# A change to a kernel

A Trainium2 kernel in raw Bass. Each change is traced through the code before it is run; then its result is given, and at the end why.

## The inputs

From the reference program:

~~~python
D_MODEL = 1024
BATCH = 1
SEQ = 256
DEPTH = 1
CTX_LEN = 256
GRID_W = 64
EPS = 1e-6
N_MOD = 6
GDN_HEADS = 8
GDN_HEAD_DIM = 128
GDN_WIDTH = GDN_HEADS * GDN_HEAD_DIM
GDN_CHUNK = 64
CONV_SIZE = 3
GLA_HEADS = 4
GLA_KEY_DIM = D_MODEL // 2
GLA_VALUE_DIM = D_MODEL
GLA_DK = GLA_KEY_DIM // GLA_HEADS
GLA_DV = GLA_VALUE_DIM // GLA_HEADS
GLA_GATE_RANK = 16
GLA_GATE_NORMALIZER = 16.0
GLA_CHUNK = 64
N_EXPERTS = 32
TOP_K = 4
D_EXPERT = D_MODEL
SWIGLU_LIMIT = 7.0
SWIGLU_ALPHA = 1.702
MOE_BLOCK = 128
IN_SPLITS = (GDN_WIDTH, GDN_WIDTH, GDN_WIDTH, GDN_WIDTH, 2 * GDN_HEADS, 2 * GDN_HEADS,
             GLA_KEY_DIM, GLA_KEY_DIM, GLA_VALUE_DIM, GLA_VALUE_DIM, 2 * GLA_GATE_RANK, 2 * D_MODEL)
D_IN = 4 * GDN_WIDTH + 4 * GDN_HEADS + 2 * GLA_KEY_DIM + 2 * GLA_VALUE_DIM + 2 * GLA_GATE_RANK + 2 * D_MODEL
F32 = jnp.float32
_first_inputs = first_inputs
_narrow_inputs = first_inputs
D_MIX = D_MODEL
N_HEADS_A = 8
HEAD_DIM_A = 64
Q_BLOCK = 128
N_HEADS_B = 8
def setup_inputs(seed=0):
    out = dict(first_inputs(seed))
    for name, value in second_inputs(seed + 1).items():
        if name != "x":
            out[name + "_2"] = value
    return out
def setup_inputs(seed=0):
    import zlib
    import numpy as np
    out = dict(_drawn_inputs(seed))
    spreads = {}
    factors = {'q_lat_norm_2': 4.714, 'conv_b_2': 6.953}
    for name, (base, spread) in spreads.items():
        noise = np.random.default_rng([zlib.crc32(name.encode()), seed]).standard_normal(out[name].shape)
        drawn = base * np.exp(spread * noise) if base else spread * noise
        out[name] = __import__('jax').numpy.asarray(drawn.astype(out[name].dtype))
    for name, factor in factors.items():
        out[name] = (out[name] * factor).astype(out[name].dtype)
    return out
~~~

## The kernel

This version passes the check below. Parts that the changes do not touch are left out, as marked.

~~~python
import math
from contextlib import ExitStack
import numpy as np
import concourse.bass as bass
from concourse import mybir
P = 128
D = 1024
KT = D // P
L = 256
NTILE = 2 * L // P
EPS = 1e-6
NMOD = 6
# ... lines 13 to 18 left out
NE = 32
# ... lines 20 to 22 left out
GU_UNITS = KT // 2
# ... lines 24 to 28 left out
HALF = 4
# ... lines 30 to 39 left out
class Chain:
    def __init__(self, eng, sem, base=0):
        self.eng, self.sem, self.n = eng, sem, base
    def __call__(self, ins, n=1):
        ins.then_inc(self.sem, n)
        self.n += n
        self.eng.wait_ge(self.sem, self.n)
        return ins
# ... lines 48 to 58 left out
    def sb(self, name, shape, dt=F32):
        return self.ctx.enter_context(self.nc.sbuf_tensor(self.stage + name, shape, dt))
    def ps(self, name, shape, dt=F32):
        return self.ctx.enter_context(self.nc.psum_tensor(self.stage + name, shape, dt))
    def sem(self, name):
        self.used.append(self.nc.alloc_semaphore(name=self.stage + name))
        return self.used[-1]
    def sems(self, name, n):
        return [self.sem(f"{name}{i}") for i in range(n)]
def wide(ap, n):
    return ap.rearrange("p (o x) -> p o x", o=1).to_broadcast([ap.shape[0], n, ap.shape[1]])
# ... lines 70 to 76 left out
        self.A, self.S = A, S
# ... lines 78 to 127 left out
def mix_in_stage(nc, A, C, S):
# ... lines 129 to 132 left out
    with Scope(nc, "mix_in_") as s:
# ... lines 134 to 141 left out
        ss, rstd = s.sb("ss", [P, NTILE]), s.sb("rstd", [P, NTILE])
# ... lines 143 to 153 left out
        bias, back, parts = s.sb("bias", [P, 768]), s.sb("bias_back", [P, 768]), s.sb("bias_parts", [P, 3, 768], BF16)
# ... lines 155 to 157 left out
        junk = S.pq[:].rearrange("p a b -> p (a b)")[:, 0:D]
# ... lines 159 to 161 left out
        s_cc, s_c, s_z, s_const, s_x, s_gb, s_w, s_w2 = (s.sem("cond_in"), s.sem("cond_silu"), s.sem("cond_zero"), s.sem("tables_in"),
# ... lines 163 to 165 left out
        s_col, s_ss, s_rv, s_rs, s_xn = s.sem("columns"), s.sem("squares"), s.sem("mean_square"), s.sem("rstd"), s.sem("xn")
        s_tr, s_xt, s_ab, s_ht, s_hc = s.sem("x_turned"), s.sem("x_copied"), s.sem("affine"), s.sem("hT_latent"), s.sem("hT_context")
# ... lines 168 to 172 left out
        TURN = {k: (i % 2, i // 2) for i, k in enumerate(USES)}
        COL_READY = {4: 1, 5: 1, 6: 1, 7: 1, 10: 2, 11: 2}
        SPREAD_READY = {8: "b4", 9: "b5"}
        def take_pm(pe, k):
            b, turn = TURN[k]
# ... lines 178 to 180 left out
        def see_pm(eng, k):
            b, turn = TURN[k]
            eng.wait_ge(s_full[b], turn + 1)
            return pm[b]
        def copied_pm(eng, k):
            b, turn = TURN[k]
# ... lines 187 to 196 left out
        with nc.Block() as block:
# ... lines 198 to 257 left out
            def _(act):
# ... lines 259 to 265 left out
                def turned(t):
                    for h in range(2):
                        act.wait_ge(s_tr, 2 * ((t + 2) % NTILE) + h + 1)
                        act.activation(S.hT[:, 4 * h:4 * h + 4, t * P:(t + 1) * P],
                                       pj[:, t % 2, h, :].rearrange("p (k n) -> p k n", k=4), ACT.Copy).then_inc(s_xt, 1)
# ... lines 271 to 302 left out
                for k in range(KT):
                    act.activation(S.hT[:, k, 0:L], S.hT[:, k, 0:L], ACT.Identity, scale=a1[:, 1, k:k + 1],
                                   bias=mcol[:, k, 1:2]).then_inc(s_hc, 1)
# ... lines 306 to 352 left out
            def _(pe):
# ... lines 354 to 378 left out
                def turn(t):
                    pe.wait_ge(s_xn, (t + 2) % NTILE + 1)
                    for h in range(2):
                        if t < 2:
                            pe.wait_ge(s_xt, 2 * t + h + 1)
                        for k in range(4):
                            i = pe.transpose(pj[:, t % 2, h, k * P:(k + 1) * P], xc[:, t, (4 * h + k) * P:(4 * h + k + 1) * P], C.ident)
                        i.then_inc(s_tr, 1)
# ... lines 387 to 588 left out
def delta_scan_stage(nc, A, C, S):
# ... lines 590 to 624 left out
    TURN = {u: (i % RING, i // RING) for i, u in enumerate(USES)}
    assert len(TURN) == len(USES)
    with Scope(nc, "delta_scan_") as s:
# ... lines 628 to 652 left out
        bank = [s.ps(f"bank{b}", [P, HALF, P]) for b in range(RING)]
# ... lines 654 to 660 left out
        s_x0, s_z = s.sem("x_start"), s.sem("tl_zeroed")
        s_bs, s_bl, s_sub, s_xs = s.sems("m_stored", 2), s.sem("m_in"), s.sems("column", 2), s.sems("x_stored", 2)
        s_x1, s_x2, s_x3 = s.sems("x_first_in", 2), s.sems("x_second_in", 2), s.sems("x_rest_in", 2)
        s_qr, s_qe, s_qg, s_eg, s_s = s.sems("q_rows_in", 2), s.sems("q_decay", 2), s.sems("qg_done", 2), s.sem("end_decay"), s.sem("state_done")
        def flat(b):
            return bank[b][:].rearrange("p h n -> p (h n)")
        def take(eng, u):
            b, turn = TURN[u]
# ... lines 669 to 671 left out
        def see(eng, u):
            b, turn = TURN[u]
            eng.wait_ge(full[b], turn + 1)
            return bank[b]
        def copied(eng, u):
            b, turn = TURN[u]
# ... lines 678 to 703 left out
        with nc.Block() as block:
# ... lines 705 to 747 left out
            def _(act):
# ... lines 749 to 809 left out
                for n in range(NTILE):
                    for i, (d, g) in enumerate(BATCH):
# ... lines 812 to 815 left out
                        if n < NTILE - 1:
                            for h in range(HALF):
                                m = act.activation(vns[i][:, h, :], b[:, h, :], ACT.Copy,
                                                   scale=S.tokq[:, d, tile(d, n), 3, HALF * g + h:HALF * g + h + 1])
# ... lines 820 to 825 left out
            def _(g):
                def mask(t):
# ... lines 828 to 937 left out
                            m.then_inc(freesem(("ks", n, d, g)), 1)
# ... lines 939 to 960 left out
            def _(pe):
                fill = lambda f: S.fill.multiply(pe, f, fbank[f % 2])
                def turn(kind, src, t, g):
                    b = take(pe, (kind, t, g))
                    for h in range(HALF):
                        m = pe.transpose(b[:, h, :], src[:, HALF * g + h, t * P:(t + 1) * P], C.ident)
                    m.then_inc(fullsem((kind, t, g)), 1)
# ... lines 968 to 1065 left out
                for n in range(NTILE):
                    if n:
                        for i, (d, g) in enumerate(BATCH):
# ... lines 1069 to 1073 left out
                            m.then_inc(fullsem(("ks", n, d, g)), 1)
# ... lines 1075 to 1101 left out
def linear_attention_stage(nc, A, C, S):
# ... lines 1103 to 1119 left out
    TURN = {u: (i % RING, i // RING) for i, u in enumerate(USES)}
    with Scope(nc, "linear_") as s:
# ... lines 1122 to 1146 left out
        bank = [s.ps(f"bank{b}", [P, 4, P]) for b in range(RING)]
        fbank = [s.ps(f"fill_bank{b}", [P, 2 * L]) for b in range(2)]
        full, free = s.sems("bank_full", RING), s.sems("bank_free", RING)
        s_in, s_tab, s_x = s.sem("gate_w_in"), s.sem("tables_in"), s.sem("projections_in")
        s_z, s_w, s_ln, s_l, s_gt, s_gc, s_rest, s_gl = (s.sems(n, 2) for n in (
            "z_biased", "exp_abs", "softplus", "log_gate", "tile_sums", "chunk_sums", "exponent", "end_decay"))
        s_ex, s_m = s.sems("exped", 2), s.sems("scaled", 2)
        s_zero, s_sum = s.sem("cleared"), s.sem("att_summed")
        def flat(u):
            return bank[TURN[u][0]][:].rearrange("p a n -> p (a n)")
        def take(eng, u):
            b, turn = TURN[u]
            if turn:
                eng.wait_ge(free[b], turn)
            return bank[b]
        def see(eng, u):
            b, turn = TURN[u]
            eng.wait_ge(full[b], turn + 1)
            return bank[b]
        def copied(eng, u):
            b, turn = TURN[u]
            eng.wait_ge(free[b], turn + 1)
# ... lines 1169 to 1172 left out
        with nc.Block() as block:
            @block.sync
            def _(sp):
# ... lines 1176 to 1178 left out
                sp.dma_start(sm[:], A.scan_masks[:, 0:2]).then_inc(s_tab, 16)
                sp.dma_start(smc[:], A.scan_masks[:, 2:4, L:2 * L]).then_inc(s_tab, 16)
                sp.dma_start(gq[:], A.fill_latent[0:NH].rearrange("c p n -> p c n")).then_inc(s_x, 16)
                sp.dma_start(gk[:], A.fill_whole[0:NH].rearrange("c p n -> p c n")).then_inc(s_x, 16)
                sp.dma_start(pick[:], A.pick_masks).then_inc(s_tab, 16)
# ... lines 1184 to 1196 left out
            def _(pe):
# ... lines 1198 to 1210 left out
                for t in range(NTILE):
                    if t == NTILE - 1:
                        fill(F0 + 5)
                    for u in range(2):
                        b = take(pe, ("v", t, u))
                        for j in range(4):
                            m = pe.transpose(b[:, j, :], vt(t, 4 * u + j), C.ident)
# ... lines 1218 to 1220 left out
                for d in d2:
                    pe.wait_ge(s_m[d], 2)
                    for n in range(STEPS):
                        b = take(pe, ("k", d, n))
                        t = tile(d, n)
                        for h in range(NH):
                            m = pe.transpose(b[:, h, :], w[d][:, h, t * P:(t + 1) * P], C.ident)
# ... lines 1228 to 1240 left out
                for d in d2:
                    for c, (kk, qq) in enumerate(((ka[d], qa[d]), (kc[d], qc[d]))):
                        pe.wait_ge(s_m[d], 4 + 2 * c)
# ... lines 1244 to 1269 left out
            def _(act):
                copy_fill = lambda f: fills.copy(act, f, fbank[f % 2])
                def exp_of(d, e, src, sc):
                    act.activation(ex[d][e % 2], src, ACT.Exp, scale=sc).then_inc(s_ex[d], 1)
                copy_fill(F0)
                act.wait_ge(s_in, 32)
                for d in d2:
                    for h in range(NH):
                        see(act, ("z", d, h))
                        act.activation(z[d][:, h, :], flat(("z", d, h)), ACT.Identity,
                                       bias=bg[:, d, h:h + 1]).then_inc(freesem(("z", d, h)), 1)
# ... lines 1281 to 1285 left out
                    act.activation(w[d][:], w[d][:], ACT.Exp, scale=-1.0).then_inc(s_w[d], 1)
# ... lines 1287 to 1289 left out
                    act.activation(w[d][:], w[d][:], ACT.Ln, bias=1.0).then_inc(s_ln[d], 1)
                    if d == 0:
                        copy_fill(F0 + 1)
                for t in range(NTILE):
                    for u in range(2):
                        see(act, ("v", t, u))
                        act.activation(gv[:, 4 * u:4 * u + 4, t * P:(t + 1) * P], bank[TURN["v", t, u][0]][:],
                                       ACT.Copy).then_inc(freesem(("v", t, u)), 1)
                    if t >= NTILE - 2:
                        copy_fill(F0 + 2 + t)
                for d in d2:
                    end = P - 1 if d == 0 else 0
                    act.wait_ge(s_gt[d], 1)
                    act.activation(egl[:, d], gt[d][:].rearrange("p h (t n) -> p h t n", n=P)[:, :, :, end],
                                   ACT.Exp, scale=IG).then_inc(s_gl[d], 1)
# ... lines 1305 to 1307 left out
                for d in d2:
                    act.wait_ge(s_rest[d], 1)
                    act.wait_ge(s_m[d], 1)
                    act.activation(z[d][:], w[d][:], ACT.Exp, scale=IG).then_inc(s_ex[d], 1)
                    copy_fill(F0 + 8 + d)
                for d in d2:
                    for n in range(STEPS):
                        see(act, ("k", d, n))
                        act.activation(ktd[d][:, n], bank[TURN["k", d, n][0]][:], ACT.Copy).then_inc(freesem(("k", d, n)), 1)
                    act.wait_ge(s_m[d], 2)
# ... lines 1318 to 1321 left out
                for d in d2:
                    act.wait_ge(s_rest[d], 3)
                    act.wait_ge(s_m[d], 3)
                    exp_of(d, 0, gc[d][:], IG)
                    act.wait_ge(s_m[d], 4)
# ... lines 1327 to 1330 left out
                for t in range(2):
                    for u in range(2):
                        see(act, ("o", t, u))
                        act.activation(S.ob[:, 4 * u:4 * u + 4, t * P:(t + 1) * P], bank[TURN["o", t, u][0]][:],
                                       ACT.Copy).then_inc(freesem(("o", t, u)), 1)
            @block.vector
            def _(v):
                def less(dst, src, at_, n, flip):
                    c = src.rearrange("p h (c n) -> p h c n", n=n)
                    o = dst.rearrange("p h (c n) -> p h c n", n=n)
                    r = c[:, :, :, at_:at_ + 1].to_broadcast(list(c.shape))
# ... lines 1342 to 1345 left out
                def scan(dst, src, mask, d):
                    for h in range(NH):
                        o, l, k = dst[:, h, :], src[:, h, :], mask[:, d, :]
                        if d:
                            o, l, k = dst[:, h, ::-1], src[:, h, ::-1], mask[:, d, ::-1]
                        m = v.tensor_tensor_scan(o, k, l, 0.0, ALU.mult, ALU.add)
                    return m
                def times(d, dst, e, x, sc, n):
                    v.wait_ge(s_ex[d], n)
                    v.scalar_tensor_tensor(dst, e, sc, x, ALU.mult, ALU.mult).then_inc(s_m[d], 1)
# ... lines 1356 to 1373 left out
                v.wait_ge(s_tab, 48)
                for d in d2:
                    v.wait_ge(s_ln[d], 1)
                    v.scalar_tensor_tensor(z[d][:], z[d][:], 0.0, w[d][:], ALU.min, ALU.subtract).then_inc(s_l[d], 1)
                    v.wait_ge(s_l[d], 1)
# ... lines 1379 to 1404 left out
                for d in d2:
                    for c in range(2):
                        for t in range(2):
# ... lines 1408 to 1410 left out
                            v.copy_predicated(at[d][:, t], wide(pick[:, d, c, :], NH), b[:]).then_inc(freesem(("att", d, t, c)), 1)
# ... lines 1412 to 1415 left out
def merge_route_stage(nc, A, C, S):
    with Scope(nc, "merge_") as s:
        block_of = lambda n: S.ring[:, n:n + 4, :].rearrange("p a b -> p (a b)")
        pz = block_of(0).rearrange("p (c n) -> p c n", n=L)
        w, s_w = [block_of(4 + 4 * n).rearrange("p (k n) -> p k n", k=KT) for n in range(2)], s.sems("branch_weights_in", 2)
        sq = S.tail[:, 1, :].rearrange("p (b n) -> p b n", n=L)
        sqb = S.h2T
# ... lines 1423 to 1429 stand in the diff
        tri = spare[:, 2 * KT * NE:2 * KT * NE + P]
        br, iota = s.sb("br", [P, NE]), s.sb("iota", [P, NE])
        lg, top, idx = s.sb("lg", [P, 2, NE]), s.sb("top", [P, 2, 8]), s.sb("idx", [P, 2, 8], U32)
        idf = s.sb("idf", [P, 2, 8])
        ex, tot, nmax = s.sb("ex", [P, 2, TOPK]), s.sb("tot", [P, 2]), s.sb("nmax", [P, 2])
        one = s.sb("one", [P, 2, TOPK, NE])
        most = s.sb("most", [P, 1])
        bank = [s.ps(f"bank{b}", [P, 2, L]) for b in range(8)]
        (s_in, s_pz, s_wo, s_x, s_sq, s_ss, s_v, s_rt, s_sil, s_ya, s_pa, s_t, s_y, s_z, s_xs, s_rs, s_tr, s_h, s_xt, s_xta, s_ln, s_sqb, s_pb) = (
            s.sem(n) for n in ("in", "branch_gates_in", "wo_in", "x_in", "squared", "sums", "chain", "rooted", "silu", "gated",
# ... lines 1440 to 1450 stand in the diff
            def _(sp):
                sp.dma_start(gain[:], A.head_gains).then_inc(s_in, 16)
                sp.dma_start(pz[:, 0:HA], A.fill_latent[HB:HB + HA].rearrange("c p n -> p c n")).then_inc(s_in, 16)
                S.fill.load(sp, F0 + 2)
                def weights(n, half):
# ... lines 1456 to 1467 left out
                sp.dma_start(wr, A.w_router.rearrange("(k p) n -> p k n", p=P)).then_inc(s_rw, 16)
                sp.dma_start(br[:], A.b_router.to_broadcast([P, NE])).then_inc(s_rw, 16)
                sp.dma_start(tri, A.before_mask).then_inc(s_tab, 16)
                sp.dma_start(iota[:], A.iota[:, 0:NE]).then_inc(s_tab, 16)
                sp.dma_start(S.slot[:], A.iota[:, 0:SLOTS]).then_inc(s_tab, 16)
                sp.dma_start(S.shift[:], A.pass_start).then_inc(s_tab, 16)
                for n in range(3):
                    sp.dma_start(S.bparts[n * NE:(n + 1) * NE].rearrange("e (b c) -> e b c", b=4),
                                 A.bias_split[n].rearrange("(b e) c -> e b c", b=4)).then_inc(s_tab, 16)
# ... lines 1477 to 1480 left out
                sp.dma_start(S.pick[:], A.bias_pick).then_inc(s_tab, 16)
# ... lines 1482 to 1484 left out
                    load_expert_unit(sp, A, S, 0, n, n)
                sp.wait_ge(S.fill.done, F1)
                sp.wait_ge(s_y, 4)
                for n in (0, 1, 7):
                    load_expert_unit(sp, A, S, 0, n, n)
# ... lines 1490 to 1496 stand in the diff
            def _(g):
# ... lines 1498 to 1503 stand in the diff
            def _(act):
                keep = lambda f: S.fill.keep(act, f, fbank(f), pz[:, 2 * HA + NPARKED + f - F0, :])
                keep(F0)
                keep(F0 + 1)
                for n, (r, first, width) in enumerate(((ra, 0, P), (rb, 4, 2 * P))):
                    act.wait_ge(s_ss, n + 1)
                    for b in range(4 if n == 0 else 2):
                        m = act.activation(r[:, 2 * b:2 * b + 2, :], bank[first + b][:], ACT.Ln, bias=C.eps[:],
                                           scale=1.0 / width)
                    m.then_inc(s_ln, 1)
                for n, r in enumerate((ra, rb)):
                    act.wait_ge(s_ln, n + 1)
                    act.activation(r[:], r[:], ACT.Exp, scale=-0.5).then_inc(s_rt, 1)
# ... lines 1517 to 1519 left out
                keep(F0 + 3)
                act.wait_ge(s_pz, 16)
                act.activation(pz[:, HA:2 * HA, :], pz[:, HA:2 * HA, :], ACT.Silu).then_inc(s_sil, 1)
                for f in range(F0 + 4, F1):
                    keep(f)
# ... lines 1525 to 1540 stand in the diff
                m.then_inc(s_e, 1)
            @block.tensor
            def _(pe):
                flat = lambda b: bank[b][:].rearrange("p a n -> p (a n)")
                fill = lambda f: S.fill.multiply(pe, f, fbank(f))
                fill(F0)
                fill(F0 + 1)
                pe.wait_ge(s_sq, 1)
                for b in range(4):
                    m = pe.matmul(flat(b), C.ones, sq[:, 2 * b:2 * b + 2, :].rearrange("p a n -> p (a n)"),
# ... lines 1551 to 1553 left out
                for h in range(HB):
                    for e in range(2):
                        m = pe.matmul(bank[4 + h // 2][:, h % 2, :], C.ones, sqb[:, 2 * h + e, :],
# ... lines 1557 to 1560 left out
                for n, src in enumerate((S.oa, S.ob)):
                    if n == 1:
                        pe.wait_ge(s_rt, 2)
                        pe.wait_ge(s_wa, 1)
                        for k in range(KT):
                            m = pe.matmul(shift, C.ones, wrb[:, k, :], start=(k == 0), stop=(k == KT - 1))
# ... lines 1567 to 1572 left out
                    pe.wait_ge(s_ya, n + 1)
                    for o in range(KT):
                        for k in range(KT):
                            m = pe.matmul(bank[4 * n + o // 2][:, o % 2, :], w[n][:, k, o * P:(o + 1) * P],
                                          src[:, k, :], start=(k == 0), stop=(k == KT - 1))
                        if n == 1 and o in (1, 3, 5):
# ... lines 1579 to 1618 stand in the diff
                v.tensor_tensor(sqb[:], S.ob[:], S.ob[:], ALU.mult).then_inc(s_sqb, 1)
                v.wait_ge(s_in, 32)
                v.wait_ge(s_rt, 1)
                v.wait_ge(s_sil, 1)
                link(v.scalar_tensor_tensor(S.oa[:], S.oa[:], gain[:, 0:1], ra[:], ALU.mult, ALU.mult))
                v.tensor_tensor(S.oa[:], S.oa[:], pz[:, 0:HA, :], ALU.mult).then_inc(s_ya, 1)
                v.wait_ge(s_rw, 32)
                v.tensor_tensor(wrb, wr, deep(S.b2[:], NE), ALU.mult).then_inc(s_wa, 1)
# ... lines 1627 to 1634 left out
                v.tensor_tensor(wr, wr, deep(S.a2[:], NE), ALU.mult).then_inc(s_wa, 1)
                v.wait_ge(s_rb, 1)
                v.tensor_tensor(br[:], shift, br[:], ALU.add).then_inc(s_br, 1)
# ... lines 1638 to 1648 left out
                    link(v.tensor_tensor(sq[:, c, :], bank[4 + b][:], pz[:, 24 + 2 * b:26 + 2 * b, :], ALU.mult))
                    v.tensor_tensor(y[:, c, :], y[:, c, :], sq[:, c, :], ALU.add).then_inc(s_y, 1)
                v.wait_ge(s_x, 16)
                def update(t, h):
                    c = slice(512 * h, 512 * h + 512)
                    v.wait_ge(s_t, 2 * t + h + 1)
# ... lines 1655 to 1694 stand in the diff
                route(v.tensor_tensor(one[:], one[:], ex[:].rearrange("p t (r o) -> p t r o", o=1)
                                      .to_broadcast([P, 2, TOPK, NE]), ALU.mult))
                route(v.tensor_reduce(S.wgt[:, :, 0:NE], one[:].rearrange("p t r n -> p t n r"), AX, ALU.add))
                v.wait_ge(s_p, 1)
# ... lines 1699 to 1705 stand in the diff
    if u < 2 * GU_UNITS:
        e, n = pair * 2 + u // GU_UNITS, u % GU_UNITS
        src = A.w_gu_units[bass.ds(e, 1), n].rearrange("e p n -> (e p) n")
    else:
        src = A.w_down_units[bass.ds(pair, 1), u - 2 * GU_UNITS].rearrange("e p n -> (e p) n")
    sp.dma_start(dst, src).then_inc(S.landed[z], 16)
def expert_stage(nc, A, C, S):
    RING = EXPERT_RING
    PER = EXPERT_UNITS
    PAIRS = NE // 2
    F = D
    with Scope(nc, "expert_") as s:
        bsel = s.sb("bsel", [3 * NE, 2, 2 * SLOTS], BF16)
        iota, shift, pick, bparts = S.slot, S.shift, S.pick, S.bparts
        sel = s.sb("sel", [P, 2, 2, SLOTS])
        selw = s.sb("selw", [P, 2, 2, SLOTS])
        spare = S.h2T.rearrange("p k n -> p (k n)")
# ... lines 1723 to 1731 left out
        (s_used, s_sel, s_gx, s_xT, s_selw, s_pt, s_put, s_glu, s_lin, s_sig, s_hid, s_tr, s_trc,
         s_yc, s_sc, s_ac, s_bs, s_bd, s_mid, s_shift, s_xv) = (s.sem(n) for n in (
# ... lines 1734 to 1750 left out
        with nc.Block() as block:
# ... lines 1752 to 1772 left out
            def _(g):
# ... lines 1774 to 1776 left out
                def body(p, ask):
                    ask()
                    with g.Fori(0, PAIRS) as i:
                        it = p * PAIRS + i
                        g.wait_ge(s_used, it * PER + (RING - GU_UNITS))
                        for j in range(2):
                            m = g.tensor_copy(bsel[:, 0, j * SLOTS:(j + 1) * SLOTS],
                                              pick[:, bass.ds(i * 2 + j, 1)].to_broadcast([3 * NE, SLOTS]))
                        m.then_inc(s_bs, 1)
                        g.wait_ge(s_used, it * PER + RING)
                        for j in range(2):
                            m = g.tensor_copy(bsel[:, 1, j * SLOTS:(j + 1) * SLOTS],
                                              pick[:, bass.ds(i * 2 + NE + j, 1)].to_broadcast([3 * NE, SLOTS]))
# ... lines 1790 to 1792 left out
            def _(v):
                def picks(e):
                    for t in range(2):
                        for j in range(2):
                            m = v.tensor_scalar(sel[:, t, j, :], iota[:], S.posp[:, t, bass.ds(e + j, 1)],
                                                S.mask[:, t, bass.ds(e + j, 1)], ALU.is_equal, ALU.mult)
# ... lines 1799 to 1826 left out
                def body(p, ask):
                    if not isinstance(p, int):
                        v.tensor_scalar(S.posp[:], S.pos[:], shift[:, bass.ds(p, 1)], None, ALU.subtract).then_inc(s_shift, 1)
# ... lines 1830 to 1852 left out
            def _(act):
                def take(n, blocks=KT):
                    act.wait_ge(s_gx, n + 1)
                    for k in range(blocks):
                        m = act.activation(xT[:, k, :], xb[k // 4][:, k % 4, :], ACT.Identity,
                                           scale=S.a2[:, k:k + 1], bias=S.b2[:, k:k + 1])
                    m.then_inc(s_xT, 1)
                def gates(it):
                    for j in range(2):
                        act.wait_ge(s_glu, it * 2 + (j + 1))
                        act.activation(sig, glu, ACT.Sigmoid, scale=ALPHA).then_inc(s_sig, 1)
                def middle(it, more):
                    for j in range(2):
                        act.wait_ge(s_tr, it * 2 + (j + 1))
                        act.activation(hidT[j], tb[j][:], ACT.Copy).then_inc(s_trc, 1)
# ... lines 1868 to 1870 left out
                    act.activation(put.rearrange("p (t n) -> p t n", n=P), tb[0][:, 0:2, :], ACT.Copy).then_inc(s_put, 1)
                    act.wait_ge(s_used, down_done(it))
                    for h in range(2):
                        act.activation(ysb[:, h, :], yb[h][:], ACT.Copy).then_inc(s_yc, 1)
# ... lines 1875 to 1886 left out
            def _(pe):
                halves = (slice(0, SLOTS), slice(SLOTS, P))
                def gather():
                    for k in range(KT):
                        for t in range(2):
                            m = pe.matmul(xb[k // 4][:, k % 4, :], S.xn[:, t, k * P:(k + 1) * P],
# ... lines 1893 to 1928 left out
                def middle(it, odd, more):
                    for j in range(2):
                        pe.wait_ge(s_hid, it * 2 + (j + 1))
                        for c in range(4):
                            m = pe.transpose(tb[j][:, c, :], hid[j][:, c * P:(c + 1) * P], C.ident)
                        m.then_inc(s_tr, 1)
# ... lines 1935 to 1939 left out
                    for t in range(2):
                        m = pe.transpose(tb[0][:, t, :], selw[:, t].rearrange("p j n -> p (j n)"), C.ident)
# ... lines 1942 to 1984 left out
HD = 64
NOPE, ROPE = 64, 32
# ... lines 1987 to 1991 left out
class Cut:
    def __init__(self, flat):
        self.flat, self.at = flat, 0
    def __call__(self, *shape):
# ... lines 1996 to 2002 left out
def second_layer_stage(nc, A, C, S, out):
    HQ = NOPE + ROPE
    BLOCKS = [(3 * WA, 512), (3 * WA + 512, IN2 - 3 * WA - 512), (0, 512), (WA, 512), (2 * WA, 512)]
    X = S.g
    with Scope(nc, "attend_") as s:
# ... lines 2008 to 2010 left out
        bias = ring(H2, 2, L)
# ... lines 2012 to 2020 left out
        turned = Cut(S.work)
# ... lines 2022 to 2038 left out
        junk, gcol = s.sb("junk", [P, D]), s.sb("gcol", [P, 2 * KT + 5 + KT])
        gg, stat, rstd, warm = s.sb("gg", [P, KT]), s.sb("stat", [P, 18]), s.sb("rstd", [P, 16]), s.sb("warm", [P, 1])
# ... lines 2041 to 2047 left out
        bank = [s.ps(f"bank{n}", [P, 4, P]) for n in range(8)]
        flat = lambda b: bank[b][:].rearrange("p a n -> p (a n)")
        pS = [bank[n][:].rearrange("p (r a) n -> p r (a n)", r=2) for n in range(2)]
        pT, pO, pY = [bank[2], bank[3]], [flat(n).rearrange("p (h n) -> p h n", n=HD) for n in (4, 5)], [bank[6], bank[7]]
        pu, py, pt = [bank[n][:].rearrange("p (r a) n -> p r (a n)", r=2) for n in (2, 3)], (0, 1, 6, 7), (4, 5)
# ... lines 2053 to 2056 left out
        (s_g2, s_ze, s_x2, s_xr, s_xn, s_t2, s_l2, s_h2, s_k, s_yd, s_zs, s_zr, s_zd, s_out, s_ra) = (s.sem(n) for n in (
            "ffn_gains_in", "zeroed_sums", "x2_done", "x2_roots", "xn2_done", "x2_turned", "hT2_low", "hT2_high", "taps",
            "down_done", "out2_squares", "out2_roots", "out2_done", "stored", "root_chain"))
        (s_gc, s_gf, s_up, s_bias, s_wo, s_z, s_m, s_gg, s_t, s_ha, s_hd, s_p, s_c, s_sq, s_rt, s_n, s_xd, s_rr) = (s.sem(n) for n in (
            "gains_in", "final_gain_in", "up_in", "key_bias_in", "wo_in", "z_done", "scaled", "gains_joined", "z_turned", "hT_low",
            "hT_high", "projected", "copied", "squares", "roots", "norms", "x_done", "scale_done"))
        (s_lt, s_ct, s_u, s_qe, s_v, s_d, s_q, s_zq, s_qa, s_q2, s_qb, s_kb) = (s.sem(n) for n in (
            "latents_turned", "latents_copied", "up_done", "up_copied", "chain", "turned_by_angle", "q_turned", "zeroed",
            "q_copied", "latent_q_turned", "latent_q_copied", "latent_k_copied"))
        (s_s, s_b, s_ng, s_e, s_pt, s_pc, s_o, s_r, s_y, s_ys, s_yr, s_yt, s_tc, s_f, s_po, s_yo, s_os, s_or, s_on) = (
            s.sem(n) for n in (
# ... lines 2068 to 2071 left out
        with nc.Block() as block:
            @block.sync
            def _(sp):
# ... lines 2075 to 2080 left out
                sp.dma_start(gf, A.final_norm_g.to_broadcast([P, D])).then_inc(s_gf, 16)
# ... lines 2082 to 2086 left out
                sp.wait_ge(s_p, 2)
                block_in(3)
                sp.dma_start(bias, A.key_bias).then_inc(s_bias, 16)
                sp.wait_ge(s_p, 4)
                block_in(4)
                sp.wait_ge(s_z, 2)
                sp.dma_start(gpost, A.norm_mix_post.to_broadcast([P, D])).then_inc(s_wo, 16)
                sp.wait_ge(s_p, 10)
# ... lines 2095 to 2097 left out
                sp.dma_start(gpost2, A.norm_ffn_post.to_broadcast([P, D])).then_inc(s_g2, 16)
# ... lines 2099 to 2123 left out
            def _(pe):
# ... lines 2125 to 2203 left out
                def turn(n):
                    pe.wait_ge(s_e, n + 1)
                    if n >= 2:
                        pe.wait_ge(s_pc, n - 1)
                    for r in range(2):
                        for k in range(2):
                            m = pe.transpose(pT[n % 2][:, 2 * r + k, :], pr[:, n % 2, r, k * P:(k + 1) * P], C.ident)
                    m.then_inc(s_pt, 1)
# ... lines 2212 to 2317 left out
            def _(act):
                def square(src, c):
                    act.activation(junk[:, 0:src.shape[1]], src, ACT.Square, accum_out=stat[:, c:c + 1]).then_inc(s_sq, 1)
# ... lines 2321 to 2325 left out
                def copy(v, t):
# ... lines 2327 to 2329 left out
                    act.activation(proj[:, t, c:c + n], flat(4 + g % 4)[:, 0:n], ACT.Copy,
                                   scale=rr[:, t:t + 1]).then_inc(s_c, 1)
# ... lines 2332 to 2380 left out
                def square_out(a, t):
                    act.wait_ge(s_y, 2 * a + t + 1)
                    act.wait_ge(s_ys, 2 * a + t + 1)
                    act.activation(junk[:, 0:WA], y[:, t, a, :], ACT.Square,
                                   accum_out=stat[:, 6 + 2 * t + a:7 + 2 * t + a]).then_inc(s_ys, 1)
                for n, (a, t, c) in enumerate(STEPS):
# ... lines 2387 to 2389 left out
                    scale = 1.0 if a == 0 else HQ ** -0.5
                    src = sc[:, n % 2] if a == 0 else pS[n % 2]
                    for r in range(2):
                        m = act.activation(pr[:, n % 2, r, :], src[:, r, :], ACT.Exp, bias=mx[:, n % 2, r:r + 1],
                                           scale=scale, accum_out=rs[:, a, t, 2 * c + r:2 * c + r + 1])
# ... lines 2395 to 2408 left out
                def parted(t):
                    for h in range(2):
                        act.wait_ge(s_po, (1, 5)[t] + h)
                        act.activation(part[:, t, h, :], flat((0, 6)[t] + h), ACT.Copy,
                                       scale=rstd[:, 6 + 2 * t:7 + 2 * t]).then_inc(s_f, 1)
# ... lines 2414 to 2437 left out
                for t in range(2):
                    act.wait_ge(s_yd, t + 1)
                    for h in range(2):
# ... lines 2441 to 2443 left out
                        act.activation(junk[:, 0:512], flat(py[q]), ACT.Square, scale=1.0 / 32,
                                       accum_out=stat[:, 14 + q:15 + q]).then_inc(s_zs, 1)
# ... lines 2446 to 2448 left out
            def _(v):
# ... lines 2450 to 2489 left out
                for t in range(2):
                    cos, sin = rope[:, 0, t, :], rope[:, 1, t, :]
                    v.wait_ge(s_u, 2 * t + 1)
                    for g in range(2):
                        src = flat(g)[:, 0:4 * HQ].rearrange("p (h n) -> p h n", n=HQ)
# ... lines 2495 to 2497 left out
                    for g in range(2):
                        src = flat(2 + g).rearrange("p (h n) -> p h n", n=NOPE + HD)
# ... lines 2500 to 2506 left out
                    def turn(dst, x1, x2, c, s_, a, b):
                        h = ROPE // 2
                        v.tensor_tensor(a, x2, s_, ALU.mult)
                        link(v.tensor_tensor(b, x1, s_, ALU.mult))
                        v.tensor_tensor(dst[..., 0:h], x1, c, ALU.mult)
                        link(v.tensor_tensor(dst[..., h:], x2, c, ALU.mult))
                        v.tensor_tensor(dst[..., 0:h], dst[..., 0:h], a, ALU.subtract)
                        link(v.tensor_tensor(dst[..., h:], dst[..., h:], b, ALU.add))
# ... lines 2515 to 2547 left out
                for n, (a, t, c) in enumerate(STEPS):
# ... lines 2549 to 2551 left out
                    if a == 0:
# ... lines 2553 to 2556 left out
                        src, neg = sc[:, n % 2], -1.0
                    else:
                        src, neg = pS[n % 2], -HQ ** -0.5
# ... lines 2560 to 2584 left out
                def normed(t):
                    v.wait_ge(s_xr, t + 1)
                    last_norm(v.reciprocal(rstd[:, 12 + t:13 + t], rstd[:, 12 + t:13 + t]))
                    v.tensor_scalar(xn2[:, t, :], X[:, t, :], rstd[:, 12 + t:13 + t], None, ALU.mult).then_inc(s_xn, 1)
# ... lines 2589 to 2642 left out
        C, S = Bag(), Bag()
        C.const = s.sb("const", [P, 2, P])
        C.ident, C.ones = C.const[:, 0, :], C.const[:, 1, :]
        C.eps = s.sb("eps", [P, 1])
        S.a2, S.b2 = s.sb("a2", [P, KT]), s.sb("b2", [P, KT])
        S.g = s.sb("gates", [P, 2, D])
        S.g1, S.g2 = S.g[:, 0, :], S.g[:, 1, :]
# ... lines 2650 to 2663 left out
            S.h2T = mix.sb("h2T", [P, 2, D])[:].rearrange("p a (b n) -> p (a b) n", n=L)
# ... lines 2665 to 2728 left out
def tables():
    i = np.arange(P)
    f = lambda a: np.ascontiguousarray(a, dtype=np.float32)
    tri = np.zeros((P, 2, P))
# ... lines 2733 to 2782 left out
~~~

## The check

Each version is built for the chip and then run in the instruction-level simulator with its race detector on. The run must end, and the outputs must be finite and agree with the reference within bounds. A version can fail by a data race, a semaphore race, a deadlock, NaN or inf, wrong values, a read of memory that it has not written, or a refusal by the build. The simulator fills memory that was never written with NaN and refuses most reads of bytes that still belong to an earlier tile.

## Change 1, to the kernel above

~~~diff
--- before.py
+++ after.py
@@ -1423,7 +1423,8 @@
         ra, rb = (S.late[:, n, :].rearrange("p (k n) -> p k n", n=L)[:, 0:k] for n, k in ((0, HA), (1, HB)))
         y, junk = ra, rb.rearrange("p h n -> p (h n)")
         gain = s.sb("gain", [P, 3])
-        ss, rstd, warm = s.sb("ss", [P, 2]), s.sb("rstd", [P, 2]), s.sb("warm", [P, 1])
+        ss, rstd, warm, rest = s.sb("ss", [P, 3]), s.sb("rstd", [P, 2]), s.sb("warm", [P, 1]), s.sb("rest", [P, 1])
+        trib, oneb, maskb = s.sb("trib", [P, P], BF16), s.sb("oneb", [P, P], BF16), s.sb("maskb", [P, 2, NE], BF16)
         spare = S.fill.o[:].rearrange("p a n -> p (a n)")
         wr = spare[:, 0:KT * NE].rearrange("p (k n) -> p k n", k=KT)
         wrb = spare[:, KT * NE:2 * KT * NE].rearrange("p (k n) -> p k n", k=KT)
@@ -1440,11 +1441,12 @@
                                "branch", "mixed", "y_done", "out_done", "x_squares", "rstd_done", "turned", "h_done",
                                "x_copied", "x_copied_high", "logs_done", "linear_squared",
                                "branch_banks"))
+        s_re = s.sem("first_half_rest")
         s_rw, s_tab, s_wa, s_rb, s_br, s_l, s_e, s_p, s_r, s_m = (s.sem(n) for n in (
             "router_w_in", "tables_in", "router_w_scaled", "shift_done", "shift_added", "logits", "exped", "placed", "route", "mask_done"))
         F0, F1 = FILL_AT["merge"]
         fbank = lambda f: bank[6 + f % 2][:].rearrange("p a n -> p (a n)")
-        pl, shift = bank[0][:, :, 0:NE], bank[5][:, 0, 0:NE]
+        pl, shift = [bank[2 * t][:, 0, 0:NE] for t in range(2)], bank[5][:, 0, 0:NE]
         pp = bank[1][:].rearrange("p a n -> p (a n)")[:, 0:3 * NE].rearrange("p (a n) -> p a n", a=3)
         with nc.Block() as block:
             @block.sync
@@ -1490,7 +1492,7 @@
                 sp.wait_ge(s_t, 4)
                 for n in (2, 3):
                     load_expert_unit(sp, A, S, 0, n, n)
-                sp.wait_ge(s_xs, 2)
+                sp.wait_ge(s_xs, 3)
                 load_expert_unit(sp, A, S, 0, 6, 6)
                 sp.wait_ge(s_tab, 128)
             @block.gpsimd
@@ -1498,6 +1500,9 @@
                 g.tensor_tensor(sq[:], S.oa[:], S.oa[:], ALU.mult).then_inc(s_sq, 1)
                 for b in (S.wgt, S.mask, S.pos, S.posp):
                     g.memset(b[:], 0.0).then_inc(s_m, 1)
+                g.memset(oneb[:], 1.0).then_inc(s_m, 1)
+                g.wait_ge(s_tab, 128)
+                g.tensor_copy(trib[:], tri).then_inc(s_m, 1)
                 g.wait_ge(s_pa, 2)
                 g.memset(S.acc, 0.0)
             @block.scalar
@@ -1525,16 +1530,32 @@
                 act.wait_ge(S.fill.copied, F1)
                 act.activation(pz[:, 16:32, :], pz[:, 16:32, :], ACT.Sigmoid).then_inc(s_sil, 1)
                 act.activation(warm[:], C.eps[:], ACT.Sqrt)
-                for t in range(2):
-                    act.wait_ge(s_z, 2 * t + 2)
-                    act.activation(junk, S.x[:, t, :], ACT.Square, accum_out=ss[:, t:t + 1]).then_inc(s_xs, 1)
-                    act.wait_ge(s_xs, t + 1)
-                    act.activation(rstd[:, t:t + 1], ss[:, t:t + 1], ACT.Sqrt, scale=1.0 / D, bias=C.eps[:]).then_inc(s_rs, 1)
-                    act.wait_ge(s_tr, t + 1)
-                    act.activation(S.h2T[:, 4:8, t * P:(t + 1) * P], bank[5 + 2 * t][:].rearrange("p a n -> p (a n)")
-                                   .rearrange("p (k n) -> p k n", k=4), ACT.Copy).then_inc(s_xta, 1)
+                def square(src, c):
+                    act.activation(junk[:, 0:src.shape[1]], src, ACT.Square, accum_out=ss[:, c:c + 1]).then_inc(s_xs, 1)
+                    act.wait_ge(s_xs, c + 1)
+                def turned(t, h, k0=0):
+                    b = 3 if k0 else 4 + 2 * t + h
+                    act.wait_ge(s_tr, 2 * t + h + 1)
+                    act.activation(S.h2T[:, 4 * h + k0:4 * h + 4, t * P:(t + 1) * P],
+                                   bank[b][:].rearrange("p a n -> p (a n)")[:, k0 * P:4 * P]
+                                   .rearrange("p (k n) -> p k n", n=P), ACT.Copy).then_inc(s_xt, 1)
+                turned(0, 0)
+                act.wait_ge(s_z, 2)
+                square(S.x[:, 0, :], 0)
+                act.activation(rstd[:, 0:1], ss[:, 0:1], ACT.Sqrt, scale=1.0 / D, bias=C.eps[:]).then_inc(s_rs, 1)
+                turned(0, 1)
+                act.wait_ge(s_z, 3)
+                square(S.x[:, 1, 0:512], 1)
+                turned(1, 0)
+                act.wait_ge(s_z, 4)
+                square(S.x[:, 1, 512:D], 2)
+                act.wait_ge(s_re, 1)
+                act.activation(rstd[:, 1:2], ss[:, 2:3], ACT.Sqrt, scale=1.0 / D, bias=rest[:]).then_inc(s_rs, 1)
+                turned(1, 1, 2)
+                act.wait_ge(s_h, 2)
+                act.activation(S.xn[:, 1, :], S.x[:, 1, :], ACT.Copy, scale=rstd[:, 1:2])
                 act.activation(warm[:], C.eps[:], ACT.Exp)
-                act.wait_ge(s_r, 5)
+                act.wait_ge(s_r, 7)
                 for t in range(2):
                     m = act.activation(ex[:, t, :], top[:, t, 0:TOPK], ACT.Exp, bias=nmax[:, t:t + 1],
                                        accum_out=tot[:, t:t + 1])
@@ -1579,40 +1600,50 @@
                             m.then_inc(s_pb, 1)
                     m.then_inc(s_pa, 1)
                 pe.wait_ge(s_wo, 16)
-                def mixed(t, h):
-                    for k in range(KT):
+                def mixed(t, h, ks=range(KT)):
+                    for k in ks:
                         if (t, h) == (0, 0) and k % 2 == 0:
                             pe.wait_ge(s_y, k // 2 + 1)
                         m = pe.matmul(flat(2 * t + h), y[:, k, t * P:(t + 1) * P],
                                       w[0][:, k, 512 * h:512 * h + 512], start=(k == 0), stop=(k == KT - 1))
-                    m.then_inc(s_t, 1)
-                def turn(t):
-                    pe.wait_ge(s_h, 1 + t)
-                    for k in range(KT):
-                        b = 4 + 2 * t + k // 4
-                        m = pe.transpose(flat(b)[:, (k % 4) * P:(k % 4 + 1) * P], S.xn[:, t, k * P:(k + 1) * P], C.ident)
+                    if ks[-1] == KT - 1:
+                        m.then_inc(s_t, 1)
+                def turn(t, h):
+                    pe.wait_ge(s_z, 2 * t + h + 1)
+                    for k in range(4):
+                        b = 3 if (t, h) == (1, 1) and k >= 2 else 4 + 2 * t + h
+                        m = pe.transpose(flat(b)[:, k * P:(k + 1) * P],
+                                         S.x[:, t, (4 * h + k) * P:(4 * h + k + 1) * P], C.ident)
                     m.then_inc(s_tr, 1)
-                def logits(t):
-                    pe.wait_ge(s_xt, t + 1)
-                    pe.wait_ge(s_xta, t + 1)
-                    for k in range(KT):
-                        m = pe.matmul(pl[:, t, :], S.h2T[:, k, t * P:(t + 1) * P], wr[:, k, :],
+                def logits(t, h):
+                    pe.wait_ge(s_xt, 2 * t + h + 1)
+                    if (t, h) == (1, 1):
+                        pe.wait_ge(s_xta, 1)
+                    for k in range(4 * h, 4 * h + 4):
+                        m = pe.matmul(pl[t], S.h2T[:, k, t * P:(t + 1) * P], wr[:, k, :],
                                       start=(k == 0), stop=(k == KT - 1))
-                    m.then_inc(s_l, 1)
+                    if h:
+                        m.then_inc(s_l, 1)
                 mixed(0, 0)
                 mixed(0, 1)
+                turn(0, 0)
                 mixed(1, 0)
-                turn(0)
-                mixed(1, 1)
-                logits(0)
-                turn(1)
-                logits(1)
-                pe.wait_ge(s_r, 7)
-                pe.matmul(pp[:, 0, :], tri, S.mask[:, 0, 0:NE], start=True, stop=True)
-                pe.matmul(pp[:, 1, :], C.ones, S.mask[:, 0, 0:NE], start=True, stop=False)
-                pe.matmul(pp[:, 1, :], tri, S.mask[:, 1, 0:NE], start=False, stop=True)
-                pe.matmul(pp[:, 2, :], C.ones, S.mask[:, 0, 0:NE], start=True, stop=False)
-                pe.matmul(pp[:, 2, :], C.ones, S.mask[:, 1, 0:NE], start=False, stop=True).then_inc(s_p, 1)
+                turn(0, 1)
+                mixed(1, 1, range(KT // 2))
+                turn(1, 0)
+                logits(0, 0)
+                logits(0, 1)
+                mixed(1, 1, range(KT // 2, KT))
+                logits(1, 0)
+                turn(1, 1)
+                logits(1, 1)
+                pe.wait_ge(s_m, 6)
+                pe.wait_ge(s_r, 11)
+                pe.matmul(pp[:, 0, :], trib[:], maskb[:, 0], start=True, stop=True)
+                pe.matmul(pp[:, 1, :], oneb[:], maskb[:, 0], start=True, stop=False)
+                pe.matmul(pp[:, 1, :], trib[:], maskb[:, 1], start=False, stop=True)
+                pe.matmul(pp[:, 2, :], oneb[:], maskb[:, 0], start=True, stop=False)
+                pe.matmul(pp[:, 2, :], oneb[:], maskb[:, 1], start=False, stop=True).then_inc(s_p, 1)
             @block.vector
             def _(v):
                 link = Chain(v, s_v)
@@ -1655,40 +1686,40 @@
                     link(v.tensor_tensor(S.xn[:, t, c], bank[2 * t + h][:].rearrange("p a n -> p (a n)"),
                                          S.g1[:, c], ALU.mult))
                     v.tensor_tensor(S.x[:, t, c], S.x[:, t, c], S.xn[:, t, c], ALU.add).then_inc(s_z, 1)
-                def normed(t):
+                route = Chain(v, s_r)
+                def root(t):
                     v.wait_ge(s_rs, t + 1)
-                    link(v.reciprocal(rstd[:, t:t + 1], rstd[:, t:t + 1]))
-                    v.tensor_scalar(S.xn[:, t, :], S.x[:, t, :], rstd[:, t:t + 1], None, ALU.mult).then_inc(s_h, 1)
-                def turned(t):
-                    v.wait_ge(s_tr, t + 1)
-                    v.tensor_copy(S.h2T[:, 0:4, t * P:(t + 1) * P], bank[4 + 2 * t][:].rearrange("p a n -> p (a n)")
-                                  .rearrange("p (k n) -> p k n", k=4)).then_inc(s_xt, 1)
+                    v.reciprocal(rstd[:, t:t + 1], rstd[:, t:t + 1]).then_inc(s_h, 1)
+                    v.wait_ge(s_h, t + 1)
+                def best(t):
+                    v.wait_ge(s_l, t + 1)
+                    route(v.scalar_tensor_tensor(lg[:, t, :], pl[t], rstd[:, t:t + 1], br[:], ALU.mult, ALU.add))
+                    route(v.max(top[:, t, :], lg[:, t, :]))
+                    route(v.max_index(idx[:, t, :], top[:, t, :], lg[:, t, :]))
                 update(0, 0)
                 update(0, 1)
-                normed(0)
+                root(0)
+                v.tensor_scalar(S.xn[:, 0, :], S.x[:, 0, :], rstd[:, 0:1], None, ALU.mult)
                 update(1, 0)
-                turned(0)
-                update(1, 1)
-                normed(1)
-                turned(1)
-                route = Chain(v, s_r)
+                v.wait_ge(s_xs, 2)
+                v.tensor_scalar(rest[:], ss[:, 1:2], 1.0 / D, EPS, ALU.mult, ALU.add).then_inc(s_re, 1)
                 v.wait_ge(s_m, 4)
                 v.wait_ge(s_tab, 128)
                 v.wait_ge(s_br, 1)
-                v.wait_ge(s_l, 2)
-                route(v.tensor_tensor(lg[:], pl, wide(br[:], 2), ALU.add))
-                for t in range(2):
-                    m = v.max(top[:, t, :], lg[:, t, :])
-                route(m)
-                for t in range(2):
-                    m = v.max_index(idx[:, t, :], top[:, t, :], lg[:, t, :])
-                route(m)
+                best(0)
+                update(1, 1)
+                v.wait_ge(s_tr, 4)
+                v.tensor_copy(S.h2T[:, 4:6, P:2 * P], bank[7][:].rearrange("p a n -> p (a n)")[:, 0:2 * P]
+                              .rearrange("p (k n) -> p k n", n=P)).then_inc(s_xta, 1)
+                root(1)
+                best(1)
                 route(v.tensor_scalar(nmax[:], top[:, :, 0], -1.0, None, ALU.mult))
                 route(v.tensor_copy(idf[:], idx[:]))
                 route(v.tensor_tensor(one[:], iota[:].rearrange("p (a b n) -> p a b n", a=1, b=1).to_broadcast([P, 2, TOPK, NE]),
                                       idf[:, :, 0:TOPK].rearrange("p t (r o) -> p t r o", o=1).to_broadcast([P, 2, TOPK, NE]),
                                       ALU.is_equal))
                 route(v.tensor_reduce(S.mask[:, :, 0:NE], one[:].rearrange("p t r n -> p t n r"), AX, ALU.add))
+                route(v.tensor_copy(maskb[:], S.mask[:, :, 0:NE]))
                 v.wait_ge(s_e, 1)
                 route(v.reciprocal(tot[:], tot[:]))
                 route(v.tensor_tensor(ex[:], ex[:], deep(tot[:], TOPK), ALU.mult))
@@ -1699,7 +1730,7 @@
                 v.tensor_reduce(most[:], pp[:, 2, :], AX, ALU.max).then_inc(s_r, 1)
                 v.tensor_copy(S.pos[:, :, 0:NE], pp[:, 0:2, :])
                 v.tensor_copy(S.posp[:, :, 0:NE], pp[:, 0:2, :])
-                v.wait_ge(s_r, 12)
+                v.wait_ge(s_r, 16)
                 v.tensor_copy(S.count[:], most[:])
 def load_expert_unit(sp, A, S, pair, u, z):
     dst = S.unit[z]
~~~

### Trace

1. Hunks in order.
- `ss` widens to [P,3]; new SBUF tiles are `rest`, `trib`, `oneb` and `maskb`.
- New semaphore `s_re`. `pl` becomes bank 0 and bank 2, columns 0:NE.
- sync: the wait before unit 6 moves from `s_xs` 2 to 3.
- gpsimd: memset `oneb`, wait `s_tab` 128, copy `tri` to `trib`; `s_m` ends at 6.
- scalar: `square`, `turned`, split mean square, `S.xn[:, 1]` scaled here, wait `s_r` 7.
- tensor: `mixed` split, `turn` and `logits` by half, turning `S.x`; bf16 placing matmuls after `s_m` 6 and `s_r` 11.
- vector: `root`, `best`, `rest`, the copy to `s_xta`, `maskb`; last wait `s_r` 16.

2. Declarations. The growth is 256 + 256 + 128 + about 8 bytes per partition, so no total is formed. First writers: `oneb` by its memset, `trib` by the Pool copy, `maskb` by `v.tensor_copy`, `rest` by `v.tensor_scalar`, and `ss` columns 0, 1, 2 by the three `square` calls. Each is waited for: `s_m` 6, `s_r` 11, `s_re` 1, `s_xs` c+1.

3. Pool. The printed table DMAs are tri, iota, slot, shift, three bparts and pick: 8 × 16 = 128. So `tri` has landed at the new wait. Do extra `s_m` increments spoil the vector wait for 4? The four buffer memsets come first on one queue, so the fourth increment still stands for `S.posp`. The Pool operands are all SBUF. Could the new wait stall something? Only `memset(S.acc)` and trib follow it; the tables are loaded by sync, whose printed waits need none of Pool's later work. The middle sync lines are left out.

4. Deadlock run.
- PE: mixed(0,0), mixed(0,1), turn(0,0) needs `s_z` 1, mixed(1,0), turn(0,1) needs 2, half of mixed(1,1), turn(1,0) needs 3, logits(0,0) needs `s_xt` 1, logits(0,1) needs 2, rest of mixed(1,1), logits(1,0) needs 3, turn(1,1) needs `s_z` 4, logits(1,1).
- DVE: update(0,0), update(0,1), `s_rs` 1, update(1,0) giving `s_z` 3, `s_xs` 2, `s_l` 1, update(1,1), `s_tr` 4, `s_rs` 2, `s_l` 2.
- ACT: `s_tr` 1, `s_z` 2, `s_rs` to 1, `s_tr` 2, `s_z` 3, `s_xs` to 2, `s_tr` 3, `s_z` 4, `s_re` 1, `s_rs` to 2, `s_tr` 4, `s_h` 2.
- Is there a cycle at best(0)? It needs logits(0,1), which needs `s_xt` 2, which needs turn(0,1) and `s_z` 2 only. update(1,1) needs `s_t` 4, which PE reaches without `s_z` 4. Every wait has an earlier source.

5. `s_t`: `ks[-1]` is 3 for the first half, with no increment, and 7 for the second. The total remains 4, and update(1,1)'s wait for 4 is met only by finished bank 3. The start flag falls at k = 0 only, and between the halves PE writes banks 6 and 0. The Trainium skill's page on PSUM says a first matmul clears bits only in its own bank, so bank 3's partial sum survives.

6. Banks.
- turn(0,0) writes 4, turn(0,1) 5, turn(1,0) 6; turn(1,1) writes 7 (columns 0:256) and 3 (columns 256:512). Were banks 4 to 7 drained? mixed(0,0) waits up to `s_y` 4, after the vector reads of `bank[4 + b]`.
- Bank 3 may be overwritten after `s_z` 4, when update(1,1) has read it.
- Bank 0 takes logits(0): `s_xt` 1 follows turn(0,0), which follows `s_z` 1. Bank 2 takes logits(1): `s_xt` 3 follows `s_z` 3. Both updates have read their banks.
- Concurrent users: best(0) reads 0 while PE writes 3 or 2; update(1,1) reads 3 while logits(1,0) writes 2 and turn(1,1) is held. DVE copies bank 7 while ACT copies bank 3. No shared bank.
- pl[1] is half accumulated in bank 2 while turn(1,1) writes 7 and 3, so its bits stay.
- pp in bank 1 comes after `s_r` 11, long after update(0,1).

7. h2T. ACT writes [0:4, 0:P], [4:8, 0:P], [0:4, P:2P], then `turned(1,1,2)` writes [6:8, P:2P] from columns 256:512 of bank 3. DVE writes [4:6, P:2P] from columns 0:256 of bank 7. All eight blocks are covered once. logits(1,1) waits `s_xt` 4 and `s_xta` 1. The alias `sqb` was last read before `s_ss` 2, which ACT waited for when computing logs.

8. Did removal of the vector-made `s_xt` lose the order of `wr` scaled by `a2`? logits(0,0) waits on ACT, which waits on turn(0,0), which waits on `s_z` 1, issued by DVE after that scaling. The skill's TensorE page calls DVE strict FIFO, so the earlier write is covered through the chain.

9. Norm. The row factor commutes: logits = rstd · (x · wr) + br, where br holds the shift; this is what `best` computes. For t = 1, `rest` = ss1/1024 + EPS, then sqrt(ss2/1024 + rest), equal to the whole mean square. `root` waits on its own `s_h` before rstd is used. A stale scalar read is thus excluded.

10. xn. `xn[:, 0]` is rewritten on DVE after `s_rs` 1, hence after `s_z` 2. ACT's write of `xn[:, 1]` follows `s_h` 2, hence update(1,1)'s add, which read xn as scratch. S.x is not written later in this stage. ACT square of columns 0:512 runs beside update(1,1) on 512:1024, disjoint. junk is 1024 wide and lies in `rb`, whose use ended before the mixing; squares are separated by `s_xs`. Unit 6 now waits for the last square, 3.

11. Route counts: best(0) 3, best(1) 6, nmax 7, idf 8, one 9, mask 10, maskb 11, reciprocal 12, ex 13, product 14, wgt 15, most 16. ACT's 7 covers nmax and both tops; PE's 11 covers maskb; the final 16 covers `most`. Masks of 0 and 1 are exact in bf16, and the sums are fp32 in PSUM. The content of `before_mask` is left out, though its name and use indicate zeros and ones. Both matmul operands are bf16, and `scalar_tensor_tensor` has one PSUM input.

12. Weighing: the riskiest new access is turn(1,1) writing bank 3, closed by `pe.wait_ge(s_z, 2 * t + h + 1)` = 4. Next is the `wr` read, closed through `s_z` 1. The residue is hidden lines, the space total, and routing ties under a changed rounding order. No fault was found; the forecast is a pass.

Verdict before the run: it passes the check (chance of passing: 86 in 100).

### Result

The version passed the check. It also gave the right result on a Trainium2 chip.

## Why change 1 passed

A near version failed with a data race:

~~~text
PsumBankConflict: PSUM bank conflict (core 0): Activation READ(merge_bank7) and the earlier DVE READ(merge_bank7) both use PSUM bank 7, partitions 0-31, and nothing orders them: the earlier instruction is DVE instruction #694 and engine Activation is only synchronized with DVE instructions through #693.
Prior Instruction I-4894 : DVE TensorCopy wait:S[merge_turned]>=4 out=[dt.float32@h2T_set+1152:[[2048, 128], [256, 2], [1, 128]]] in=[dt.float32@merge_bank7_set:[[512, 128], [1, 256]]]  update:S[merge_x_copied_high]++1
[cut]
~~~

From that version to this one:

~~~diff
--- before.py
+++ after.py
@@ -1535,7 +1535,8 @@
                     act.wait_ge(s_xs, c + 1)
                 def turned(t, h, k0=0):
+                    b = 3 if k0 else 4 + 2 * t + h
                     act.wait_ge(s_tr, 2 * t + h + 1)
                     act.activation(S.h2T[:, 4 * h + k0:4 * h + 4, t * P:(t + 1) * P],
-                                   bank[4 + 2 * t + h][:].rearrange("p a n -> p (a n)")[:, k0 * P:4 * P]
+                                   bank[b][:].rearrange("p a n -> p (a n)")[:, k0 * P:4 * P]
                                    .rearrange("p (k n) -> p k n", n=P), ACT.Copy).then_inc(s_xt, 1)
                 turned(0, 0)
@@ -1611,5 +1612,6 @@
                     pe.wait_ge(s_z, 2 * t + h + 1)
                     for k in range(4):
-                        m = pe.transpose(flat(4 + 2 * t + h)[:, k * P:(k + 1) * P],
+                        b = 3 if (t, h) == (1, 1) and k >= 2 else 4 + 2 * t + h
+                        m = pe.transpose(flat(b)[:, k * P:(k + 1) * P],
                                          S.x[:, t, (4 * h + k) * P:(4 * h + k + 1) * P], C.ident)
                     m.then_inc(s_tr, 1)
~~~

The easiest place to break is the last turned block, which two engines evacuate at once. Both ACT's `turned(1, 1, 2)` and DVE's copy into `S.h2T[:, 4:6, P:2 * P]` are released by the same event: `s_tr` reaching 4 after `turn(1, 1)`. Nothing orders one copy against the other. They are safe only because they use different banks: DVE reads `bank[7]` columns 0 to 255, and ACT reads bank 3 columns 256 to 511, through `b = 3 if k0 else 4 + 2 * t + h`. PE fills them to match with `b = 3 if (t, h) == (1, 1) and k >= 2 else 4 + 2 * t + h`.

In the near version both expressions gave 4 + 2 + 1 = 7. Its message names that pair: an Activation READ and the earlier DVE READ (TensorCopy I-4894, waiting for `merge_turned` >= 4) on bank 7. The columns were disjoint and both accesses were reads, yet they still conflict. The rule is in the message and in the Trainium skill's page on PSUM, which counts reads against reads by bank and quadrant.

Bank 3 is free for the transposes. `pe.wait_ge(s_z, 2 * t + h + 1)` waits for 4, which `update(1, 1)` raises after its read of bank 3. PE's later `logits(1, 1)` writes bank 2.

The trace in hindsight. The forecast was right. Step 6 decided it: it placed turn(1,1) in banks 7 and 3, found that DVE copies 7 while ACT copies 3, and tied bank 3's reuse to `s_z` 4. Step 12 names the write to bank 3 as the riskiest access. The near run shows that the split of the two reads was the thing to guard, and step 6 had closed that too. One statement in step 10 is false: the ACT square of columns 0:512 cannot run beside update(1,1), because DVE passes `v.wait_ge(s_xs, 2)`, which that square raises, before it reaches update(1,1); the two are ordered, so the conclusion of no hazard stands. Step 4 is also incomplete at best(0): in PE's order logits(0,1) follows turn(1,0), so it needs `s_z` 3 as well, which update(1,0) raises before best(0). The result settles the open doubts on hidden lines, the space total and changed rounding in routing, for the inputs run. Step 3 (middle sync lines), step 6 (the loop head around `bank[4 + b]`) and step 11 (the content of `before_mask`) rested partly on left-out lines; step 11 guessed from the name.

To carry over. When a change splits the evacuation of one PSUM tile between ACT and DVE behind the same semaphore value, check that the two reads lie in different banks (or quadrants), since disjoint columns and read-only access do not prevent a bank conflict.
